# A change to a kernel

A Trainium2 kernel in raw Bass. Each change is traced through the code before it is run; then its result is given, and at the end why.

## The inputs

From the reference program:

~~~python
D_MODEL = 1024
BATCH = 1
SEQ = 1024
DEPTH = 1
POOL_WIDTH = D_MODEL // 2
POOL_WINDOWS = (2, 4, 8, 16)
POOL_GROUP = POOL_WIDTH // len(POOL_WINDOWS)
LRU_WIDTH = D_MODEL - POOL_WIDTH
LRU_HEADS = 8
LRU_HEAD_DIM = LRU_WIDTH // LRU_HEADS
CONV_WIDTH = 4
LRU_C = 8.0
MIX_WIDTH = POOL_WIDTH + LRU_WIDTH
IN_WIDTH = POOL_WIDTH + 2 * LRU_WIDTH
D_FF = ((8 * D_MODEL // 3 + 255) // 256) * 256
EPS = 1e-6
kernel_name = "hymba_pool_rglru_block"
_drawn_inputs = setup_inputs
def setup_inputs(seed: int = 0) -> dict:
    key = jax.random.key(seed)
    ks = jax.random.split(key, 24)
    f32 = jnp.float32
    def nrm(k, shape, fan_in):
        return jax.random.normal(k, shape, f32) * (fan_in ** -0.5)
    def gain(k, shape):
        return 1.0 + 0.05 * jax.random.normal(k, shape, f32)
    x = jax.random.normal(ks[0], (BATCH, SEQ, D_MODEL), f32)
    ln1_g = gain(ks[1], (DEPTH, D_MODEL))
    w_in = nrm(ks[2], (DEPTH, D_MODEL, IN_WIDTH), D_MODEL)
    pool_w = nrm(ks[3], (DEPTH, len(POOL_WINDOWS), POOL_GROUP, POOL_GROUP), POOL_GROUP)
    pool_scale = 1.0 + 0.1 * jax.random.normal(ks[4], (DEPTH, POOL_WIDTH), f32)
    conv_w = nrm(ks[5], (DEPTH, CONV_WIDTH, LRU_WIDTH), CONV_WIDTH)
    conv_b = 0.02 * jax.random.normal(ks[6], (DEPTH, LRU_WIDTH), f32)
    w_a = nrm(ks[7], (DEPTH, LRU_HEADS, LRU_HEAD_DIM, LRU_HEAD_DIM), LRU_HEAD_DIM)
    b_a = 0.02 * jax.random.normal(ks[8], (DEPTH, LRU_WIDTH), f32)
    w_i = nrm(ks[9], (DEPTH, LRU_HEADS, LRU_HEAD_DIM, LRU_HEAD_DIM), LRU_HEAD_DIM)
    b_i = 0.02 * jax.random.normal(ks[10], (DEPTH, LRU_WIDTH), f32)
    u = jax.random.uniform(ks[11], (DEPTH, LRU_WIDTH), f32, minval=0.9, maxval=0.999)
    s = u ** (1.0 / LRU_C)
    lam = jnp.log(s) - jnp.log1p(-s)
    gn_pool_g = gain(ks[12], (DEPTH, POOL_WIDTH))
    gn_lru_g = gain(ks[13], (DEPTH, LRU_WIDTH))
    w_out = nrm(ks[14], (DEPTH, MIX_WIDTH, D_MODEL), MIX_WIDTH)
    ln2_g = gain(ks[15], (DEPTH, D_MODEL))
    w_ffn_gate = nrm(ks[16], (DEPTH, D_MODEL, D_FF), D_MODEL)
    w_ffn_up = nrm(ks[17], (DEPTH, D_MODEL, D_FF), D_MODEL)
    w_ffn_down = nrm(ks[18], (DEPTH, D_FF, D_MODEL), D_FF)
    lnf_g = gain(ks[19], (D_MODEL,))
    return {"x": x, "ln1_g": ln1_g, "w_in": w_in, "pool_w": pool_w, "pool_scale": pool_scale,
            "conv_w": conv_w, "conv_b": conv_b, "w_a": w_a, "b_a": b_a, "w_i": w_i, "b_i": b_i,
            "lam": lam, "gn_pool_g": gn_pool_g, "gn_lru_g": gn_lru_g, "w_out": w_out,
            "ln2_g": ln2_g, "w_ffn_gate": w_ffn_gate, "w_ffn_up": w_ffn_up,
            "w_ffn_down": w_ffn_down, "lnf_g": lnf_g}
def setup_inputs(seed=0):
    import zlib
    import numpy as np
    out = dict(_drawn_inputs(seed))
    spreads = {}
    factors = {'b_a': 21.86, 'b_i': 8.0}
    for name, (base, spread) in spreads.items():
        noise = np.random.default_rng([zlib.crc32(name.encode()), seed]).standard_normal(out[name].shape)
        drawn = base * np.exp(spread * noise) if base else spread * noise
        out[name] = __import__('jax').numpy.asarray(drawn.astype(out[name].dtype))
    for name, factor in factors.items():
        out[name] = (out[name] * factor).astype(out[name].dtype)
    return out
~~~

## The kernel

This version passes the check below. Parts that the changes do not touch are left out, as marked.

~~~python
from contextlib import ExitStack
import concourse.bass as bass
from concourse import mybir
F32 = mybir.dt.float32
F32R = mybir.dt.float32r
ALU = mybir.AluOpType
ACT = mybir.ActivationFunctionType
P = 128
KIB = 1024
def hymba_pool_rglru_block(nc, x, ln1_g, w_in, pool_w, pool_scale, conv_w, conv_b, w_a, b_a, w_i, b_i,
                           lam, gn_pool_g, gn_lru_g, w_out, ln2_g, w_gate, w_up, w_down, lnf_g, out):
    S, D = x.shape[1], x.shape[2]
# ... lines 13 to 37 left out
    with ExitStack() as ctx:
# ... lines 39 to 119 left out
        ident = at("ident", 202.5, [P, P])
# ... lines 121 to 137 left out
        psum = [ctx.enter_context(nc.psum_tensor(f"bank{b}", [P, 512], F32)) for b in range(8)]
        pj, pg, pt = psum[0:4], psum[4:6], psum[6:8]
# ... lines 140 to 160 left out
        n_hi_ok = sem("n_hi_ok")
# ... lines 162 to 187 left out
        n_lo_ok = sem("n_lo_ok")
# ... lines 189 to 214 left out
        xT_ok = sem("xT_ok")
# ... lines 216 to 234 left out
        def cols(c):
            return slice(c * P, (c + 1) * P)
# ... lines 237 to 244 left out
        def y_parts(g, m):
            if g == 0:
                return y0_hi[m][:], y0_lo[m][:]
            return y1_hi[:, :, cols(m)], y1_lo[:, :, cols(m)]
# ... lines 249 to 330 left out
        def _(sp_q):
            def load_w_in(c):
# ... lines 333 to 335 left out
                sp_q.dma_start(w_raw[:, c % 2], w_in_v[:, :, cols(COLS[c])]).then_inc(w_in_slot[c % 2], 16)
            def load_x(t):
                sp_q.dma_start(h[:, t, :], xf[cols(t), :]).then_inc(x_in[t], 16)
# ... lines 339 to 377 left out
            def load_gu(f):
                for w, view in enumerate((w_gate_v, w_up_v)):
                    sp_q.dma_start(gu_raw[f % 2][:, w], view[:, :, cols(f)]).then_inc(gu_in[f % 2], 16)
# ... lines 381 to 384 left out
            sp_q.dma_start(gu_raw[1][:, 0], w_gate_v[:, :, cols(1)]).then_inc(gate_1_in, 16)
            sp_q.wait_ge(op_ok, 4 * TT)
            sp_q.dma_start(gu_raw[1][:, 1], w_up_v[:, :, cols(1)]).then_inc(gu_in[1], 16)
# ... lines 388 to 431 left out
            for j, t in enumerate(FIN_ORDER):
                if j < 4:
                    sp_q.wait_ge(fin_act_ok, j + 1)
                    sp_q.dma_start(outf[cols(t), :], h[:, t, :]).then_inc(stored, 16)
                else:
                    sp_q.wait_ge(fin_act_ok, j + 1)
                    sp_q.dma_start(outf[cols(t), 0:512], h[:, t, 0:512]).then_inc(stored, 16)
                    sp_q.wait_ge(fin_ok, j - 3)
                    sp_q.dma_start(outf[cols(t), 512:1024], h[:, t, 512:1024]).then_inc(stored, 16)
            sp_q.wait_ge(stored, 16 * (TT + 4))
        @block.gpsimd
        def _(pool):
# ... lines 444 to 451 left out
            step(pool.memset(ident[:], 0.0))
            pool.affine_select(out=ident[:], in_=ident[:], compare_op=ALU.not_equal, fill=1.0, base=0,
# ... lines 454 to 479 left out
            def nT_lo_a(m):
                pool.wait_ge(raw_ok, 2 * m + 1)
                pool.wait_ge(n_hi_ok, 2 * (TT + m) + 1)
                pool.tensor_tensor(nT_lo[:, 0:KH, cols(m)], raw[0][:, :, cols(m)], f32(nT_hi[:, 0:KH, cols(m)]),
# ... lines 484 to 489 left out
            for n in range(2 * TT):
# ... lines 491 to 493 left out
                pool.tensor_tensor(lo, y[g][:, :, cols(m)], f32(hi), ALU.subtract).then_inc(ys_lo_ok, 1)
# ... lines 495 to 507 left out
        def _(act):
# ... lines 509 to 513 left out
            def nT_hi_part(n):
                for b in range(2):
                    act.wait_ge(xT_ok, 2 * n + b + 1)
                    bank = pt_of(n)[b]
                    if n >= TT:
                        act.copy(raw[b][:, :, cols(n % TT)], bank[:].rearrange("p (k n) -> p k n", k=4))\
                            .then_inc(raw_ok, 1)
                    act.copy(nT_hi[:, 4 * b:4 * b + 4, cols(n % TT)],
# ... lines 522 to 559 left out
            def evacuate(c, i):
# ... lines 561 to 571 left out
                if c < POOL0:
# ... lines 573 to 580 left out
                    else:
                        src_ = pj[u % 4][:]
# ... lines 583 to 585 left out
                elif c < GATE0:
                    if i == 1:
                        act.copy(ub[c % 2][:, padded(i)], pj[u % 4][:]).then_inc(u_ok, 1)
                else:
                    src_ = ub[c % 2][:, padded(0)] if i == 0 else pj[u % 4][:]
# ... lines 591 to 642 left out
            def y_hi_part(n):
# ... lines 644 to 653 left out
                act.copy(y_parts(g, m)[0], y[g][:, :, cols(m)]).then_inc(ys_hi_ok, 1)
# ... lines 655 to 894 left out
        def _(dve):
# ... lines 896 to 936 left out
            def nT_lo_part(n):
                for b in range(2):
                    dve.wait_ge(n_hi_ok, 2 * n + b + 1)
                    dst = (slice(None), slice(4 * b, 4 * b + 4), cols(n % TT))
                    dve.tensor_tensor(nT_lo[dst], pt_of(n)[b][:].rearrange("p (k n) -> p k n", k=4), f32(nT_hi[dst]),
                                      ALU.subtract).then_inc(n_lo_ok, 1)
            def first_half(c):
# ... lines 944 to 946 left out
                dve.tensor_tensor(ub[c % 2][:, padded(0)], pj[u % 4][:], rb[:], ALU.mult).then_inc(u_first_ok, 1)
# ... lines 948 to 970 left out
            for t in range(4):
                dve.tensor_scalar(diag[:, cols(t)], ident[:], rstd[:, t:t + 1], None, ALU.mult).then_inc(diag_ok, 1)
# ... lines 973 to 1059 left out
            def group_variance(g):
                dve.wait_ge(ss_ok, g + 1)
                dve.tensor_scalar(gvar[:, g * TT:(g + 1) * TT], pt[g][:, 0:TT], 1.0 / GW, EPS, ALU.mult, ALU.add)\
# ... lines 1063 to 1096 left out
            def add_projection(n):
# ... lines 1098 to 1101 left out
                dve.scalar_tensor_tensor(out=dst, in0=pj[n % 4][:], scalar=grstd[:, g * TT + m:g * TT + m + 1],
# ... lines 1103 to 1116 left out
            def nT_lo_b(m):
                dve.wait_ge(raw_ok, 2 * m + 2)
                dve.wait_ge(n_hi_ok, 2 * (TT + m) + 2)
                dve.tensor_tensor(nT_lo[:, KH:KT, cols(m)], raw[1][:, :, cols(m)], f32(nT_hi[:, KH:KT, cols(m)]),
# ... lines 1121 to 1366 left out
        def _(pe):
            def three_pass(bank, pairs, between=()):
                n = len(pairs)
                for k, (s_hi, s_lo, m_hi, m_lo) in enumerate(pairs):
                    pe.matmul(bank, s_lo, m_hi, start=(k == 0), stop=False)
                    pe.matmul(bank, s_hi, m_lo, start=False, stop=False)
                    ins = pe.matmul(bank, s_hi, m_hi, start=False, stop=(k == n - 1))
                    if k in between:
                        between[k]()
                return ins
            def transposes(n, xs):
                pe.wait_ge(xs_ok, n + 1)
                for b in range(2):
                    if n == TT:
                        pe.wait_ge(var_ok, NB + 2)
                    if 4 <= n <= TT:
                        pe.wait_ge(n_lo_ok, b + 1 if n == 4 else 2 * (n - 1) + b + 1)
                    elif n > TT:
                        pe.wait_ge(n_hi_ok, 2 * (n - 1) + b + 1)
                    for k in range(4):
                        ins = pe.transpose(pt_of(n)[b][:, cols(k)], xs[n % 2][:, cols(4 * b + k)], ident[:])
                    ins.then_inc(xT_ok, 1)
            def project(c, i, between=()):
                u = position(c, i)
                if i == 0:
                    pe.wait_ge(w_lo_ok, c + 1)
                if c <= 1:
                    pe.wait_ge(n_lo_ok, TT * (i + 1))
                if u >= 4:
                    c_, i_ = UNITS[u - 4]
                    if i_ == 0:
                        pe.wait_ge(u_first_ok, c_ + 1)
                    else:
                        pe.wait_ge(u_ok, u_count(c_))
                s = c % 2
                three_pass(pj[u % 4][:], [(w_hi[s][:, k], w_lo[s][:, k], nT_hi[:, k, half(i)], nT_lo[:, k, half(i)])
                                          for k in range(KT)], between).then_inc(proj_ok, 1)
            def gates(j, i):
                if i == 0:
                    pe.wait_ge(xc_ok, j + 1)
                for g in range(2):
                    n = 4 * j + 2 * i + g
                    if n >= 2:
                        pe.wait_ge(gate_evac, n - 1)
                    if n == 0:
                        pe.wait_ge(vec_ok, 1)
                        pe.wait_ge(rb_ok, 1)
                        pe.wait_ge(small_in, 16 * 5)
                    pe.matmul(pg[n % 2][:], gate_w[g][:, j], xc[j % 2][:, half(i)], start=True, stop=True)\
                        .then_inc(gates_ok, 1)
            def pool_product(p):
                pe.wait_ge(d_ok, p + 1)
                for i in range(2):
                    w = 2 * p + i
                    if p == 0:
                        pe.wait_ge(gate_evac, 4 * GT - 1 + i)
                    else:
                        pe.wait_ge(pool_y, w - 1)
                    pe.matmul(pg[w % 2][:], pool_ws[:, p], xc[p % 2][:, half(i)], start=True, stop=True)\
                        .then_inc(poolmm_ok, 1)
            def group_sums(g):
                pe.wait_ge(ssum_ok, (GT - 1) * (g + 1))
                for m in range(TT):
                    ins = pe.matmul(pt[g][:, m:m + 1], ssum[g][:, cols(m)], ones[:, 0:1], start=True, stop=True)
                ins.then_inc(ss_ok, 1)
            def project_out(n):
                q, m = OUT[n]
                hi, lo = y_parts(q // 2, m)
                if q in (0, 2):
                    pe.wait_ge(ys_lo_ok, TT * (q // 2) + m + 1)
                if m == 0:
                    pe.wait_ge(wo_lo_ok, 4 if q >= 2 else q + 1)
                if n < 4:
                    c_, i_ = UNITS[2 * NC_IN - 4 + n]
                    if i_ == 0:
                        pe.wait_ge(u_first_ok, c_ + 1)
                    else:
                        pe.wait_ge(u_ok, u_count(c_))
                else:
                    pe.wait_ge(op_evac, n - 3)
                three_pass(pj[n % 4][:], [(hi[:, k], lo[:, k], wo_hi[q][:, k], wo_low(q, k))
                                          for k in range(GT)]).then_inc(op_ok, 1)
# ... lines 1449 to 1454 stand in the diff
            transposes(5, xc)
            project(1, 0, {1: lambda: transposes(6, xc), 4: lambda: transposes(7, xc)})
            def broadcast_roots():
                pe.wait_ge(diag_ok, 4)
                pe.matmul(pg[1][:], ones_sq[:], diag[:], start=True, stop=True).then_inc(bcast_ok, 1)
            project(0, 1, {3: broadcast_roots})
            project(1, 1)
            gates(0, 0)
            for c in range(2, NC_IN):
                project(c, 0)
                if 0 <= c - 2 < GT:
                    gates(c - 2, 1)
                if 0 <= c - POOL0 - 2 < GT:
                    pool_product(c - POOL0 - 2)
                if c == NC_IN - 1:
                    group_sums(0)
                project(c, 1)
                if 0 <= c - 1 < GT:
                    gates(c - 1, 0)
            for n in range(4 * TT):
                project_out(n)
                if n == 4:
                    group_sums(1)
                q, m = OUT[n]
                if q == 2 and m >= 2:
                    transposes(TT + m - 2, xs2)
            def product(bank, pairs, opens, closes):
                n = len(pairs)
                for j, (s_hi, s_lo, m_hi, m_lo) in enumerate(pairs):
                    pe.matmul(bank, s_lo, m_hi, start=(opens and j == 0), stop=False, skip_group_check=True)
                    pe.matmul(bank, s_hi, m_lo, start=False, stop=False, skip_group_check=True)
                    ins = pe.matmul(bank, s_hi, m_hi, start=False, stop=(closes and j == n - 1),
                                    skip_group_check=True)
                return ins
            def b_block(name, k):
                if name[0] == "T":
                    tile, j, b, t = T_AT[name]
                    return tile[:, k, half(j)], T_lo[b][:, k, half(t)]
                kk, t = (int(name[1]) - 1) * KH + k, int(name[2]) - 1
                return nT_hi[:, kk, half(t)], nT_lo[:, kk, half(t)]
            def weight_tile(n, k):
                return hi_of(n)[:, k], lo_of(n)[:, k]
            B_OF = {"M1": "B11", "M6": "T2", "M2": "B21", "M7": "T3", "M5": "T1", "M4": "T4", "M3": "B22"}
            def gate_up_product(f, pr):
                n = entry(f, pr)
                pe.wait_ge(r_lo_ok, n + 1)
                if pr == "M1":
                    if f == 1:
                        pe.wait_ge(pool_y, 2 * GT)
                    else:
                        pe.wait_ge(silu1_ok, f - 1)
                        if f == 3:
                            pe.wait_ge(hid2_ok, 1)
                if pr == "M6" and f >= 2:
                    if f == 2:
                        pe.wait_ge(hid1_ok, 1)
                    elif f == 3:
                        pe.wait_ge(silu1_ok, 2)
                    else:
                        pe.wait_ge(c21_ok, f - 2)
                if pr == "M5" and f >= 2:
                    if f == 2:
                        pe.wait_ge(silu2_ok, 1)
                    elif f == 3:
                        pe.wait_ge(c21_ok, 1)
                    else:
                        pe.wait_ge(c12_ok, f - 2)
                if f == 1 and pr == "M5":
                    pe.wait_ge(n_hi_ok, 4 * TT)
                if f == 1 and B_OF[pr][0] == "T":
                    pe.wait_ge(t_lo_ok, 2 * ("T2", "T3", "T1", "T4").index(B_OF[pr]) + 2)
                if pr == "M2":
                    pe.wait_ge(m1_ok, f)
                if pr == "M7":
                    pe.wait_ge(u2_ok, f)
                if pr == "M4":
                    pe.wait_ge(u3_ok, f)
                if pr == "M3":
                    pe.wait_ge(c22_ok, f)
                product(chain_bank(f, CHAIN[pr])[:], [(*weight_tile(n, k), *b_block(B_OF[pr], k))
# ... lines 1535 to 1561 left out
            def down_pair(s, m):
                j = s % STEPS
                return h_hi[j][:, cols(m)], h_lo[j][:, cols(m)], d_hi[j][:], d_lo[j][:]
# ... lines 1565 to 1610 left out
~~~

## The check

Each version is built for the chip and then run in the instruction-level simulator with its race detector on. The run must end, and the outputs must be finite and agree with the reference within bounds. A version can fail by a data race, a semaphore race, a deadlock, NaN or inf, wrong values, a read of memory that it has not written, or a refusal by the build. The simulator fills memory that was never written with NaN and refuses most reads of bytes that still belong to an earlier tile.

## Change 1, to the kernel above

~~~diff
--- before.py
+++ after.py
@@ -1449,6 +1449,8 @@
             pe.wait_ge(consts, NCONST)
             for t in range(4):
                 transposes(t, xc)
+            for n in range(22):
+                pe.transpose(pj[2][:, cols(n % 4)], ident[:], ident[:])
             project(0, 0, {6: lambda: transposes(4, xc)})
             pe.wait_ge(rows_in, 16 * 8)
             pe.transpose(pg[0][:, 0:NROWS], vrows[0:NROWS, :], ident[0:NROWS, 0:NROWS]).then_inc(vT_ok, 1)
~~~

### Trace

1. There is one hunk. After `for t in range(4): transposes(t, xc)` and before `project(0, 0, ...)`, the PE stream gains 22 instructions `pe.transpose(pj[2][:, cols(n % 4)], ident[:], ident[:])`. They write `pj[2]`, which is `psum[2]` (one bank of 512 fp32), and read `ident`. No semaphore is incremented or awaited.

2. Operands. `ident` is [128, 128] at 202.5 KiB and has the same dtype role as in `ident[:]` of the existing transposes. The output columns are 0:128, 128:256, 256:384, 384:512, which fill one bank exactly. For n = 0, 11, 21 the column blocks are 0, 3, 1. An fp32 transpose into an fp32 PSUM bank is legal on TensorE.

3. Is `ident` written before the read? Pool writes it with `pool.memset(ident[:], 0.0)` and `affine_select`, and PE executes `pe.wait_ge(consts, NCONST)` ahead of `transposes(0, xc)`, which reads the same tensor. The new reads come later on the same queue, so this closes.

4. Do the new writes collide with each other or with `project(0, 1)`? The printed call order puts unit (0,0) at 0, (1,0) at 1, (0,1) at 2, and (1,1) at 3, if `UNITS` follows it. So `pj[2]` is next accumulated by (0,1), whose first matmul has `start=(k == 0)`. The Trainium skill's tensor engine page states that matmuls start and complete in program order, and a first_mm matmul clears the bank's bits and overwrites. Leftover identity data therefore does not reach the sum. This side is sound.

5. Who uses `pj[2]` before the added lines? The candidate is `pt_of(n)`, whose definition is left out. The waits in `transposes` constrain it:
   `if 4 <= n <= TT: pe.wait_ge(n_lo_ok, b + 1 if n == 4 else 2 * (n - 1) + b + 1)`.
   For n = 0, 1, 2, 3 there is no wait for a bank to be free. For n = 4 the count is b + 1, which is the evacuation of n = 0. For n = 5 it is 8 + b + 1, the evacuation of n = 4.

6. What bank map fits? If n = 0 to 3 shared the pair `pt`, then n = 4 would have to await n = 3 (counts 7 and 8), not n = 0 (counts 1 and 2). So n = 0 and n = 4 share a pair, while n = 1, 2, 3 have pairs of their own. Each tile takes two banks, so n = 0 to 3 take eight. `psum` has exactly eight: `pj` 0-3, `pg` 4-5, `pt` 6-7. Hence `pj[2]` holds half of a transposed tile from n = 1, 2 or 3.

7. Who reads that half? ACT, in `nT_hi_part`, does `act.copy(nT_hi[:, 4 * b:4 * b + 4, ...` from `bank` after `xT_ok` reaches 2n + b + 1. DVE, in `nT_lo_part`, reads `pt_of(n)[b][:]` after `n_hi_ok` reaches 2n + b + 1 and then raises `n_lo_ok`.

8. What ordered the reuse of `pj` in the version before? In `project`, `if c <= 1: pe.wait_ge(n_lo_ok, TT * (i + 1))`. With S = 1024, TT is 8, so `project(0, 0)` awaits 8 = 2·4, which is precisely the evacuation of all halves of n = 0 to 3. That wait also fits step 6. It stands after the added block.

9. Could an earlier wait cover the new writes? PE has passed only `consts` and `xs_ok` ≥ 4. `xs_ok` says that scaled input n = 3 is in `xc`; reuse of `xc[n % 2]` needs the earlier transposes to be finished, which does not need DVE's reading of their banks. The producer of `xs_ok` is left out, so a chain through that engine's own order could cover n = 1 at most plausibly. For n = 2 or 3, the reads follow `xT_ok` increments made just before the new block, and nothing printed makes PE wait for them.

10. Consequence: right after tile 3's transposes issue, PE overwrites `pj[2]` with identity blocks while ACT and DVE still have to read the tile there. The Trainium skill's PSUM page says that a TensorE write and another engine's access to the same bank and quadrant collide, and must be semaphore-guarded. Values would also be spoiled in `nT_hi` or `nT_lo`, but the detector sees the unordered pair as it happens.

11. Weighing: operand legality, `ident` and the later accumulation close. The missing `n_lo_ok` wait ahead of the writes to `pj[2]` does not. The remaining doubt is the unseen `pt_of`, though the eight-bank count and the value 8 support the map. The forecast is a data race on bank 2.

Verdict before the run: it fails with a data race (chance of passing: 8 in 100).

### Result

The version failed with a data race.

~~~text
PsumBankConflict: PSUM bank conflict (core 0): PE WRITE(bank2) and the earlier Activation READ(bank2) both use PSUM bank 2, partitions 0-31, and nothing orders them: the earlier instruction is Activation instruction #8 and engine PE is only synchronized with Activation instructions through #4.
Prior Instruction I-992 : ACT TensorCopy wait:S[xT_ok]>=5 out=[dt.float32r@nT_hi_50_set+256:[[8192, 128], [1024, 4], [1, 128]]] in=[dt.float32@bank2_set:[[512, 128], [1, 512]]]  update:S[n_hi_ok]++1
Current Instruction I-4730 :  PE Matmult out=[dt.float32@bank2_set:[[512, 128], [1, 128]]] in=[dt.float32@ident_211_set:[[128, 128], [1, 128]], dt.float32@ident_211_set:[[128, 128], [1, 128]]] start_tensor_calc=True stop_tensor_calc=True is_transpose=True tile_size=(128, 128) tile_position=(0, 0) 
~~~

## Trying a fix

Step 10 found this fault. In the message, bank 2 is `pj[2]`; `S[xT_ok]>=5` equals 2n + b + 1 for n = 2, b = 0. Activation's copy is #8, PE is synchronized through #4. DVE reads that half too, then raises `n_lo_ok` to 5, which PE must await.

~~~diff
--- before.py
+++ after.py
@@ -1450,4 +1450,5 @@
             for t in range(4):
                 transposes(t, xc)
+            pe.wait_ge(n_lo_ok, 5)
             for n in range(22):
                 pe.transpose(pj[2][:, cols(n % 4)], ident[:], ident[:])
~~~

DVE raises `n_lo_ok` to 5 after its own read of bank 2 and after Activation's copy, so the wait orders both reads ahead of all 22 transposes. No deadlock is expected: `project(0, 0)` already awaits 8 without PE work in between. `project(0, 1)` restarts the bank. The left-out parts must raise the count tile by tile, as the printed waits imply, and must not use bank 2 otherwise; that risk is small. Chance of passing: 93 in 100.

The patched version passed the check.

The run confirms that a wait for 5 orders both reads of the bank ahead of the 22 transposes, and that no second fault was hidden; the patched version was not run on a chip. The patch cures the fault and keeps all 22. It gives up the overlap of the added transposes with the reads of tile 2's first half, not with tile 3's. The forecast's tile-by-tile count rests on left-out lines, as it says.

## Why change 1 failed

The rule comes from the message and from the Trainium skill's PSUM page: a TensorE write and a ScalarE or VectorE read of one bank and quadrant need a semaphore between them. Before the change, `pe.wait_ge(n_lo_ok, TT * (i + 1))` inside `project(0, 0)` stood ahead of every later write to `pj` and supplied that order. The results on a chip could be spoiled, by a collision or by identity data read as tile 2 (not run).

The trace in hindsight. Steps 5 to 9 decided it: the `n_lo_ok` counts narrow the bank map, and the wait for 8 stands after the new block. Step 10 overstates the timing: it says that ACT still has to read the tile when PE overwrites it, but the message lists the ACT read as the earlier instruction, so it shows a missing order, not a read of spoiled data. Step 6 inferred the map because `pt_of` is left out, and left open whether `pj[2]` belongs to tile 1, 2 or 3; the message settles it as the first half of tile 2. Step 9 rested on the left-out producer of `xs_ok` when it limited earlier cover to tile 1; the message shows that whatever cover there was stopped short of the blamed read. The DVE half of step 10 follows from the printed `nT_lo_part`, though the message names only the ACT read.

To carry over. When filler TensorE writes are placed into a PSUM bank ahead of its usual first user, check whether the wait that frees the bank from its earlier tile stands inside that user's code, and so after the new writes.
